# A change to a kernel

A Trainium2 kernel in Tile. Each change is traced through the code before it is run; then its result is given, and at the end why.

## The inputs

From the reference program:

~~~python
D_MODEL = 1024
BATCH = 1
SEQ = 256
DEPTH = 2
CHUNK = 128
EPS = 1e-6
A_GROUPS = 4
A_GROUP_DIM = 128
A_WIDTH = A_GROUPS * A_GROUP_DIM
B_HEADS = 4
B_KEY_DIM = 64
B_VAL_DIM = 128
B_QK_WIDTH = B_HEADS * B_KEY_DIM
B_V_WIDTH = B_HEADS * B_VAL_DIM
B_GATE_RANK = 16
B_GATE_NORMALIZER = 16.0
EVEN_SPLITS = (A_WIDTH, A_WIDTH, B_QK_WIDTH, B_QK_WIDTH, B_GATE_RANK, B_V_WIDTH, B_V_WIDTH)
EVEN_IN = sum(EVEN_SPLITS)
EVEN_MIX_WIDTH = A_WIDTH + B_V_WIDTH
C_HEADS = 16
C_HEAD_DIM = 64
C_WIDTH = C_HEADS * C_HEAD_DIM
ODD_SPLITS = (C_WIDTH, C_WIDTH, C_WIDTH, C_WIDTH, C_HEADS)
ODD_IN = sum(ODD_SPLITS)
D_FF_DENSE = 2816
N_EXPERTS = 8
TOP_K = 2
D_FF_EXPERT = 3584
N_EVEN = (DEPTH + 1) // 2
N_ODD = DEPTH // 2
kernel_name = "hybrid_gmlp_gla_fox_moe_trunk"
_drawn_inputs = setup_inputs
def setup_inputs(seed: int = 0) -> dict:
    key = jax.random.key(seed)
    ks = iter(jax.random.split(key, 32))
    f32 = jnp.float32
    def nrm(shape, scale):
        return jax.random.normal(next(ks), shape, f32) * scale
    def gain(shape):
        return 1.0 + 0.05 * jax.random.normal(next(ks), shape, f32)
    d = D_MODEL
    return {
        "x": jax.random.normal(next(ks), (BATCH, SEQ, d), f32),
        "even_norm_mix": gain((N_EVEN, d)),
        "even_w_in": nrm((N_EVEN, d, EVEN_IN), d ** -0.5),
        "even_gate_up": nrm((N_EVEN, B_GATE_RANK, B_QK_WIDTH), B_GATE_RANK ** -0.5),
        "even_gate_bias": nrm((N_EVEN, B_QK_WIDTH), 0.1),
        "even_w_s": nrm((N_EVEN, A_GROUPS, CHUNK, CHUNK), CHUNK ** -0.5),
        "even_b_s": 1.0 + 0.1 * jax.random.normal(next(ks), (N_EVEN, A_GROUPS, CHUNK), f32),
        "even_ln_g": gain((N_EVEN, A_WIDTH)),
        "even_ln_b": nrm((N_EVEN, A_WIDTH), 0.02),
        "even_head_g": gain((N_EVEN, B_HEADS, B_VAL_DIM)),
        "even_w_o": nrm((N_EVEN, EVEN_MIX_WIDTH, d), EVEN_MIX_WIDTH ** -0.5),
        "even_norm_ffn": gain((N_EVEN, d)),
        "even_ffn_w1": nrm((N_EVEN, d, D_FF_DENSE), d ** -0.5),
        "even_ffn_w3": nrm((N_EVEN, d, D_FF_DENSE), d ** -0.5),
        "even_ffn_w2": nrm((N_EVEN, D_FF_DENSE, d), D_FF_DENSE ** -0.5),
        "odd_norm_mix": gain((N_ODD, d)),
        "odd_w_in": nrm((N_ODD, d, ODD_IN), d ** -0.5),
        "odd_forget_bias": 2.0 + 0.5 * jax.random.normal(next(ks), (N_ODD, C_HEADS), f32),
        "odd_q_g": gain((N_ODD, C_HEAD_DIM)),
        "odd_k_g": gain((N_ODD, C_HEAD_DIM)),
        "odd_w_o": nrm((N_ODD, C_WIDTH, d), C_WIDTH ** -0.5),
        "odd_norm_ffn": gain((N_ODD, d)),
        "odd_router": nrm((N_ODD, d, N_EXPERTS), d ** -0.5),
        "odd_exp_w1": nrm((N_ODD, N_EXPERTS, d, D_FF_EXPERT), d ** -0.5),
        "odd_exp_w3": nrm((N_ODD, N_EXPERTS, d, D_FF_EXPERT), d ** -0.5),
        "odd_exp_w2": nrm((N_ODD, N_EXPERTS, D_FF_EXPERT, d), D_FF_EXPERT ** -0.5),
        "final_norm": gain((d,)),
    }
def setup_inputs(seed=0):
    import zlib
    import numpy as np
    out = dict(_drawn_inputs(seed))
    spreads = {}
    factors = {'even_ln_b': 3.491, 'odd_q_g': 4.599, 'odd_k_g': 4.676}
    for name, (base, spread) in spreads.items():
        noise = np.random.default_rng([zlib.crc32(name.encode()), seed]).standard_normal(out[name].shape)
        drawn = base * np.exp(spread * noise) if base else spread * noise
        out[name] = __import__('jax').numpy.asarray(drawn.astype(out[name].dtype))
    for name, factor in factors.items():
        out[name] = (out[name] * factor).astype(out[name].dtype)
    return out
~~~

## The kernel

This version passes the check below. Parts that the changes do not touch are left out, as marked.

~~~python
import numpy as np
from contextlib import ExitStack
import concourse.bass as bass
import concourse.tile as tile
from concourse import mybir
from concourse.bass import ds
F32 = mybir.dt.float32
F32R = mybir.dt.float32r
BF16 = mybir.dt.bfloat16
U32 = mybir.dt.uint32
I32 = mybir.dt.int32
AF = mybir.ActivationFunctionType
OP = mybir.AluOpType
AX = mybir.AxisListType
D = 1024
# ... lines 16 to 18 left out
ND = 4
LATE = (12, 3)
AT = 7
FL = 9
# ... lines 23 to 29 stand in the diff
    "even_w_in": ((1536, 128), (1024, 512), (512, 512), (1552, 512), (0, 512), (2064, 512)),
    "even_w_o": ((0, 512), (512, 512)),
    "even_ffn_w1": ((0, 256),) + tuple((c, 512) for c in range(256, 2816, 512)),
    "even_ffn_w3": ((0, 256),) + tuple((c, 512) for c in range(256, 2816, 512)),
# ... lines 34 to 53 left out
        tt = (r // m) * 2 * m + m + r % m
# ... lines 55 to 61 left out
def body(tc, A, out):
    nc = tc.nc
    V, S, T, G = nc.vector, nc.scalar, nc.tensor, nc.gpsimd
    ctx = ExitStack()
    with ctx:
        perm = ctx.enter_context(tc.tile_pool(name="perm", bufs=1))
        rawp = ctx.enter_context(tc.tile_pool(name="rawp", bufs=RAW_A))
        sp = ctx.enter_context(tc.tile_pool(name="sp", bufs=SPB))
        sm = ctx.enter_context(tc.tile_pool(name="sm", bufs=2))
# ... lines 71 to 74 left out
            return psum.tile([128, 512], F32, name="mm", tag=mm_tags[-1], bufs=1)
        def P_tr():
            return psum.tile([128, 512], F32, name="tr", tag="tr", bufs=2)
        def P_y():
            return psum.tile([128, 512], F32, name="y", tag="y", bufs=2)
        big = ctx.enter_context(tc.tile_pool(name="big", bufs=1))
# ... lines 81 to 90 left out
        small = perm.tile([128, 3], F32, name="small")
# ... lines 92 to 102 left out
        class Slot:
            def __init__(self, pool, tag):
                self.pool, self.tag = pool, tag
            def tile(self, shape, dtype, name, tag):
                return self.pool.tile(shape, dtype, name=name, tag=self.tag)
        raws = [rawp] * RAW_A
        count, once = [0], {}
# ... lines 110 to 114 left out
            r = src.tile([128, 2048], F32, name="raw", tag="raw")
# ... lines 116 to 141 left out
        def split(rs):
# ... lines 143 to 155 left out
        queue = {}
        def q(op, /, *a, **k):
            with ExitStack() as st:
                for i in queue.values():
                    st.enter_context(tc.issue_after(i))
                r = op(*a, **k)
            queue[r.ins.engine] = r.ins
            return r
# ... lines 164 to 188 left out
        def to_T(src, n, dst_h, dst_l, d0):
            pt = P_tr()
# ... lines 191 to 196 left out
        def rms(tt, g, after=None, h=None):
# ... lines 198 to 210 left out
        def first_norm(mx, src, wsrc):
# ... lines 212 to 217 left out
            raw = load(wsrc)[0]
            hT = tuple(perm.tile([128, 8, 256], F32R, name=n, tag=n) for n in ("hTh", "hTl"))
# ... lines 220 to 222 left out
            gp, pt = [P_y(), P_y()], {}
# ... lines 224 to 232 left out
            def turn(tt, c):
                pt[tt, c] = P_tr() if len(pt) < 2 else P_mm()
                for j in range(4):
                    q(T.transpose, pt[tt, c][:, j * 128:(j + 1) * 128],
                      h[tt][:, (c * 4 + j) * 128:(c * 4 + j + 1) * 128], ident)
            def part(tt, c, i):
                d = [t[:, c * 4:c * 4 + 4, tt * 128:(tt + 1) * 128] for t in hT]
                pv = pt[tt, c].rearrange("p (j t) -> p j t", j=4)
                if i:
                    q(V.tensor_sub, d[1], pv, d[0].bitcast(F32))
                else:
                    q(S.activation, d[0], pv, AF.Copy)
# ... lines 245 to 280 left out
        def norm_T(g):
            hh = perm.tile([128, 8, 256], F32R, name="hTh", tag="hTh")
            hl = perm.tile([128, 8, 256], F32R, name="hTl", tag="hTl")
# ... lines 284 to 310 left out
        def proj_T_g(aT, rs, sink, nb=4):
# ... lines 312 to 324 left out
        def drain(g):
            for _ in g:
                pass
        def weave(mains, side):
            wait = 0
            for m in mains:
                for _ in m:
                    while side is not None and wait <= 0:
                        wait = next(side, None)
                        if wait is None:
                            side = None
                    wait = (wait or 0) - 1
            if side is not None:
                drain(side)
        def proj(*a, **k):
            drain(proj_g(*a, **k))
        def proj_T(*a, **k):
            drain(proj_T_g(*a, **k))
        def logsig(pool, dst, z, n, bias=0.0):
# ... lines 344 to 365 left out
        def gated(ps1, ps3, n, pool=None):
            nonlocal last_silu
            s1 = (pool or sm).tile([128, 512], F32, name="s1", tag="s1", bufs=2)[:, :n]
            last_silu = S.activation(s1, ps1, AF.Silu)
            V.tensor_mul(s1, ps3, s1)
            return s1
        def dense_ffn(aT, fp, norm):
            w1, w3, w2 = "even_ffn_w1", "even_ffn_w3", A["even_ffn_w2"][0]
            F = w2.shape[0]
            fs = [(0, F % 512)] * (F % 512 > 0) + [(f0, 512) for f0 in range(F % 512, F, 512)]
            def turn(s1, n):
                res = []
                for tt in range(2):
                    fh = fp.tile([128, 4, 128], F32R, name="fh", tag="fh", bufs=2)
                    fl = fp.tile([128, 4, 128], F32R, name="fl", tag="fl", bufs=2)
                    to_T(s1[tt], n // 128, fh, fl, 0)
                    res.append((fh, fl))
                return res
# ... lines 384 to 397 left out
            prev = None
            for i, (f0, n) in enumerate(fs):
                p1, p3 = {}, {}
# ... lines 401 to 407 left out
                if prev is not None:
                    fT = turn(prev[0], prev[2])
                drain(g1)
                if prev is not None:
                    down(prev[1], prev[2], fT)
                drain(g3)
                prev = ([gated(p1[tt], p3[tt], n, fp) for tt in range(2)], f0, n)
            return down(prev[1], prev[2], turn(prev[0], prev[2]), norm)
        def even_mixer(mx):
# ... lines 417 to 458 left out
            drain(qk)
# ... lines 460 to 468 left out
            st = mx.tile([128, 2, 256], F32, name="state")
# ... lines 470 to 472 left out
            def linear_attention():
# ... lines 474 to 511 left out
                pt = P_tr()
# ... lines 513 to 572 left out
            def sink_v(tt, ps):
                gv = sm.tile([128, 512], F32, name="gv", tag="s1", bufs=2)
# ... lines 575 to 627 left out
        def odd_mixer(hT, mx, slots, dram):
# ... lines 629 to 638 left out
            def sink_qk(dst, scale, c):
                def f(tt, ps):
# ... lines 641 to 649 left out
                    def turn():
                        pt = P_tr()
                        for j in range(4):
                            T.transpose(pt[:, j * 128:(j + 1) * 128], n[:, j * 128:(j + 1) * 128], ident)
                        pv = pt.rearrange("p (j t) -> p j t", j=4)
                        dv = dst[:, c * 4:(c + 1) * 4, tt * 128:(tt + 1) * 128]
                        if scale is None:
                            S.activation(dv, pv, AF.Copy)
                        else:
                            V.tensor_scalar(dv, pv, scale, None, op0=OP.mult)
# ... lines 660 to 667 left out
            pt = P_tr()
# ... lines 669 to 702 left out
            rs = mx.tile([128, 2, 16], F32, name="rs", tag="sel")
            oall = slots[4].tile([128, 2, D], F32, name="oall", tag="raw")
            lp = slots[6].tile([128, 4, 512], F32, name="lp", tag="raw")
            turns = [0, 0]
# ... lines 707 to 731 left out
            def turn_p(lg):
                pt = P_tr()
# ... lines 734 to 739 left out
            def values(tt, hs, pT, po):
                for j, h in enumerate(hs):
                    for sb in range(tt + 1):
                        T.matmul(po[:, (h % 8) * 64:(h % 8 + 1) * 64],
                                 pT[:, (j * (tt + 1) + sb) * 128:(j * (tt + 1) + sb + 1) * 128],
                                 v[:, sb, h * 64:(h + 1) * 64], start=sb == 0, stop=sb == tt)
# ... lines 746 to 784 left out
            last = proj_g(hT, wcols(win, 3584, 512), sink_og(1), tt_outer=True)
# ... lines 786 to 796 left out
        def moe(mp):
            ew1, ew3, ew2 = (A[f"odd_exp_w{i}"] for i in (1, 3, 2))
            FC = ew1.shape[1]
            def w_of(e, f):
                return tuple(w[e, f].rearrange("p (k n) -> p k n", k=k)
                             for w, k in ((ew1, 8), (ew3, 8), (ew2, 4)))
# ... lines 803 to 807 left out
            hn = [sm.tile([128, D], F32, name="hn", tag="h") for _ in range(2)]
# ... lines 809 to 816 left out
            pos = mp.tile([128, 2, 8], F32, name="pos")
            pp = [P_y(), P_y()]
            iota = cst[:, C_IOTA:C_IOTA + 128]
            iota_s = cst[:, C_STRICT:C_STRICT + 128]
            first = w_of(0, 0)
            l1, l3 = load(first[0]), load(first[1])
            hT = (perm.tile([128, 8, 256], F32R, name="hTh", tag="hTh"),
                  perm.tile([128, 8, 256], F32R, name="hTl", tag="hTl"))
            ss = mp.tile([128, 2, 2], F32, name="ss2")
            rs = mp.tile([128, 2], F32, name="rs2")
            pt, pl = {}, {}
# ... lines 828 to 854 left out
            def hi_w(i):
                wh = sp.tile([128, 1024], F32R, name="wh", tag="wh").rearrange("p (k n) -> p k n", k=2)
                wl = sp.tile([128, 1024], F32R, name="wl", tag="wl").rearrange("p (k n) -> p k n", k=2)
                q(S.activation, wh, l1[i // 2][:, (i % 2) * 2:(i % 2) * 2 + 2], AF.Copy)
                w1.append((wh, wl))
            def lo_w(i):
                for j in range(2):
                    q(V.tensor_sub, w1[i][1][:, j], l1[i // 2][:, (i % 2) * 2 + j], w1[i][0][:, j].bitcast(F32))
# ... lines 863 to 869 left out
            def top(tt):
                yield q(V.tensor_reduce, lg[:, tt], pl[tt].rearrange("p (a e) -> p e a", a=2),
                        axis=AX.X, op=OP.add)
                yield q(V.max, v8[:, tt], lg[:, tt])
                yield q(V.max_index, i8[:, tt], v8[:, tt], lg[:, tt])
                yield q(V.tensor_copy, f8[:, tt], i8[:, tt, 0:2])
                yield q(V.tensor_scalar, oh[:, tt], iota_e, f8[:, tt, 0:1], None, op0=OP.is_equal)
                yield q(V.scalar_tensor_tensor, maskb[:, tt], iota_e, f8[:, tt, 1:2], oh[:, tt],
                        op0=OP.is_equal, op1=OP.add)
            def place(tt):
                if tt:
                    q(T.matmul, pp[1][:, 0:8], cb[:, 128:256], maskb[:, 0], start=True, stop=False)
                q(T.matmul, pp[tt][:, 0:8], cb[:, 0:128], maskb[:, tt], start=tt == 0, stop=True)
            def select(tt):
                yield q(V.scalar_tensor_tensor, mask[:, tt], iota_e, f8[:, tt, 1:2], oh[:, tt],
# ... lines 885 to 899 stand in the diff
                for k in range(ND):
                    a, w = tsl(hT, k, tt), [v[:, k % 2] for v in w1[k // 2]]
                    q(T.matmul, pl["d", tt], a[i == 1], w[i == 2], start=i + k == 0,
# ... lines 903 to 919 stand in the diff
            square(1, 0); hi_w(1)
            turn_h(0, 0); turn_h(0, 1)
            hi_h(0, 0); square(1, 1); hi_h(0, 1)
            dense(0, 0)
            lo_h(0, 0); rstd(1); lo_h(0, 1)
            dense(0, 1)
# ... lines 926 to 928 left out
            lo_w(1)
            dense(0, 2)
            hi_h(1, 0); hi_h(1, 1); lo_h(1, 0); lo_h(1, 1)
            drain(top(0))
            route(1, 0); route(1, 1)
            fs = big.tile([128, 2, 512], F32, name="fs", tag="b0")
            hi_d(0)
            place(0); dense(1, 0); dense(1, 1)
# ... lines 937 to 951 stand in the diff
                q(V.reciprocal, w1, w1)
                q(V.tensor_mul, ex, ex, w1)
                q(V.tensor_sub, gt, mask, oh)
                q(V.tensor_mul, gt, gt, ex[:, :, None].to_broadcast([128, 2, 8]))
                for tt in range(2):
                    q(V.scalar_tensor_tensor, gt[:, tt], oh[:, tt], w1[:, tt:tt + 1], gt[:, tt],
                      op0=OP.mult, op1=OP.add)
                pc = P_tr()[:, 0:8]
                for tt in range(2):
                    q(T.matmul, pc, cb[:, 128:256], maskb[:, tt], start=tt == 0, stop=tt == 1)
                B = [128, 8, 8]
                cnt, key, rank = (mp.tile([128, 8], F32, name=n) for n in ("cnt", "key", "rank"))
                t3, own = (cst[:, C_ONES + c:C_ONES + c + 64].rearrange("p (a b) -> p a b", a=8)
# ... lines 965 to 971 stand in the diff
                q(V.tensor_tensor, own, rank[:, None, :].to_broadcast(B), iota_e[:, :, None].to_broadcast(B),
                  op=OP.is_equal)
                def pick(dst, src):
                    q(V.tensor_mul, t3, own, src[:, None, :].to_broadcast(B))
                    q(V.tensor_reduce, dst, t3, axis=AX.X, op=OP.add)
                order = mp.tile([128, 8], F32, name="order")
                pick(order, iota_e)
                q(V.tensor_copy, oint, order)
                gr = mp.tile([128, 2, 8], F32, name="gr")
                for tt in range(2):
                    pick(posr[:, tt], pos[:, tt])
                    pick(gr[:, tt], gt[:, tt])
                q(S.activation, gs[:, :, :, 0], gr, AF.Copy)
                q(V.tensor_sub, gs[:, :, :, 1], gr, gs[:, :, :, 0].bitcast(F32))
                q(V.tensor_scalar, cap, rank, float(NB), -64.0, op0=OP.is_ge, op1=OP.mult)
                q(V.tensor_scalar, cap, cap, 128.0, None, op0=OP.add)
                left = mp.tile([128, 8], F32, name="left")
# ... lines 989 to 995 stand in the diff
            posr = mp.tile([128, 2, 8], F32, name="posr")
# ... lines 997 to 1003 stand in the diff
                    lo = mp.tile([128, D], F32R, name="lo")
                else:
                    t = mp.tile([128, 2, D], F32R, name="hl", tag="hl")
                    hi, lo = t[:, 0], t[:, 1]
                q(S.activation, hi, hn[tt], AF.Copy)
                q(V.tensor_sub, lo, hn[tt], hi.bitcast(F32))
                hp.append((hi, lo))
            def side_of(par):
                return [b[:, :, par * 128:(par + 1) * 128] for b in xb]
            class Job:
                def __init__(self, w_of, posm, gate, small=False):
                    self.w_of, self.posm, self.gate, self.small = w_of, posm, gate, small
                    self.mate = None
            def gather(jobs, iotas, par):
                n = len(jobs)
                sel = mp.tile([128, 2, 256], F32R, name="sel", tag="sel")
                for i, job in enumerate(jobs):
                    job.sel = sel[:, :, i * 128:(i + 1) * 128]
                    for tt in range(2):
                        q(V.tensor_scalar, job.sel[:, tt], iotas[i], job.posm[:, tt], None, op0=OP.is_equal)
                yield
                xh, xl = jobs[0].cur = side_of(par)
                if n == 2:
                    jobs[1].cur = few_at(0, 512, "xs").rearrange("p (k t) -> p k t", k=8)
                w = 128 * n
                m = 512 // w
                for k0 in range(0, 8, m):
                    pg = P_tr()
                    for k in range(k0, k0 + m):
                        for t in range(4):
                            q(T.matmul, pg[:, (k - k0) * w:(k - k0 + 1) * w],
                              hp[t % 2][t // 2][:, k * 128:(k + 1) * 128], sel[:, t % 2, 0:w], start=t == 0, stop=t == 3)
                    yield
                    pv = pg.rearrange("p (j t) -> p j t", j=m)
                    ks = slice(k0, k0 + m)
                    q(S.activation, xh[:, ks], pv[:, :, 0:128], AF.Copy)
                    q(V.tensor_sub, xl[:, ks], pv[:, :, 0:128], xh[:, ks].bitcast(F32))
                    if n == 2:
# ... lines 1042 to 1048 stand in the diff
                for tt in range(2):
                    q(T.matmul, pb[:, 256:258], job.sel[:, tt], job.gate[:, tt], start=tt == 0, stop=tt == 1)
                yield
                if job.small:
                    job.sT = few_at(1536, 256, "sT")
# ... lines 1054 to 1065 stand in the diff
                    job.yb = big.tile([128, 2, 2, 512], F32R, name="yb", tag="b0")
                    for c, y in enumerate(job.y):
                        q(S.activation, job.yb[:, 0, c], y, AF.Copy, scale=job.gv)
                        q(V.scalar_tensor_tensor, job.yb[:, 1, c], y, job.gv, job.yb[:, 0, c].bitcast(F32),
                          op0=OP.mult, op1=OP.subtract)
                        yield
            def spread(job, ps, c, tt):
                ts = slice(tt * 128, (tt + 1) * 128)
                if job.small:
                    r = slice(c * 64, c * 64 + 64)
                    q(T.matmul, ps, job.sT[r, ts], job.yb[r], start=True, stop=True)
                    return
                for i in range(2):
                    q(T.matmul, ps, job.sT[:, ts], job.yb[:, i, c], start=i == 0, stop=i == 1)
            def add_to(job, cs, tt):
                pss = [P_tr() if c else P_mm() for c in cs] if job.small else [P_mm()]
                for c, ps in zip(cs, pss):
                    spread(job, ps, c, tt)
                yield
                for c, ps in zip(cs, pss):
                    q(V.tensor_add, x[:, tt, half(c)], x[:, tt, half(c)], ps)
            def scatter(job):
                return [add_to(job, cs, tt) for cs in (((0, 1),) if job.small else ((0,), (1,)))
                        for tt in range(2)]
# ... lines 1090 to 1101 stand in the diff
                    if (kind, st) not in raw:
                        job, f = steps[st]
                        raw[kind, st] = load(job.w_of(f)["ACB".index(kind)], (kind, st) == ("B", n - 1))
                    src = raw[kind, st][j // 2]
                    m = src.shape[1] // 2
                    return src[:, (j % 2) * m:(j % 2 + 1) * m]
                def is_small(t):
                    return steps[t[1]][0].small
                def ahead():
                    while state["split"] < len(seq):
                        kind, st, j = t = seq[state["split"]]
                        if is_small(t):
                            if state["split"] >= state["mm"] + SMALL_AHEAD:
                                break
                            quarter_of(kind, st, j)
                            state["split"] += 1
                            continue
                        ready = sum(not is_small(u) for u in seq[state["mm"]:state["split"]])
                        if ready >= (SPB if state["mm"] < len(seq) - LATE[0] else LATE[1]):
                            break
                        state["split"] += 1
                        src = quarter_of(kind, st, j)
                        m = src.shape[1]
                        wh = sp.tile([128, 1024], F32R, name="wh", tag="wh").rearrange("p (k n) -> p k n", k=m)
                        wl = sp.tile([128, 1024], F32R, name="wl", tag="wl").rearrange("p (k n) -> p k n", k=m)
                        q(S.activation, wh, src, AF.Copy)
                        q(V.tensor_sub, wl, src, wh.bitcast(F32))
                        wq[kind, st, j] = (wh, wl)
                def quarter(kind, st, j, ps, a, start, stop):
                    job = steps[st][0]
                    if job.small:
# ... lines 1133 to 1142 left out
                        state["mm"] += 1
                        return
                    wh, wl = wq.pop((kind, st, j))
                    if kind == "B":
                        prods = [(c, j, w[:, 0, half(c)], i) for w, i in ((wh, 0), (wl, 0), (wh, 1))
                                 for c in range(2)]
                        if stop:
                            prods.sort(key=lambda t: t[0])
                    else:
                        prods = ([(0, 2 * j + m, wh[:, m], i) for m in range(2) for i in range(2)] +
                                 [(0, 2 * j + m, wl[:, m], 0) for m in range(2)])
                    for t, (c, k, w, i) in enumerate(prods):
                        of = [p[0] for p in prods]
                        q(T.matmul, ps[c], a[i][:, k], w, start=start and c not in of[:t],
# ... lines 1157 to 1174 stand in the diff
                        work = later if state["open"] or not urgent else urgent
                        if next(work[0], "end") is None:
                            state["open"] = work is later
                            return
                        if work is later:
                            work.pop(0)
                            if state["open"]:
                                state["open"] = False
                                return
                        else:
                            work.pop(0)
                def downs(st, fT):
                    job, f = steps[st]
                    if f == 0:
                        job.y = [psum.tile([128, 512], F32, name="ys", tag="m3", bufs=1)] if job.small \
                            else [P_y(), P_y()]
                    for j in range(4):
                        quarter("B", st, j, job.y, fT, f == 0 and j == 0, f == FC - 1 and j == 3)
                        yield j
                        ahead()
# ... lines 1195 to 1201 stand in the diff
                        if first and i == 0 and j < ND // 2:
                            if j:
# ... lines 1204 to 1260 stand in the diff
                    close(job)
                else:
                    drain(evict(job))
                    for g in scatter(job):
                        drain(g)
            def turn(s1, small, dst=None):
                pf = P_tr()
                m = 2 if small else 4
                for j in range(m):
                    q(T.transpose, pf[:, j * 128:(j + 1) * 128], s1[:, j * 128:(j + 1) * 128], ident)
                if small:
                    t = few_at(1024, 256, "fTs").rearrange("p (k t) -> p k t", k=4)
                    q(S.activation, t.rearrange("p (h c) t -> p c h t", h=2),
                      pf[:, 0:256].rearrange("p (c h t) -> p c h t", c=2, h=2), AF.Copy)
                    return t
                if dst is None:
                    t = sm.tile([128, 2, 4, 128], F32R, name="fT", tag="gain", bufs=1)
                    dst = t[:, 0], t[:, 1]
                pv = pf.rearrange("p (j t) -> p j t", j=4)
                q(S.activation, dst[0], pv, AF.Copy)
                q(V.tensor_sub, dst[1], pv, dst[0].bitcast(F32))
                return dst
            def close(job):
# ... lines 1284 to 1286 left out
                drain(evict(job))
# ... lines 1288 to 1295 left out
                def put(tt, c):
                    q(V.scalar_tensor_tensor, hf[:, tt, half(c)], x[:, tt, half(c)], rs[:, tt:tt + 1],
# ... lines 1298 to 1301 left out
            def dyn(reg):
                def w_at(f):
                    return tuple(w[ds(reg, 1), f].rearrange("e p (k n) -> p (e k) n", k=k)
                                 for w, k in ((ew1, 8), (ew3, 8), (ew2, 4)))
                return w_at
            def ranked(r):
                at = []
                def w_at(f):
                    if not at:
# ... lines 1311 to 1342 stand in the diff
                        ge = mp.tile([128, 2, 2], F32R, name="ge")
                        gf = gt[:, :, ds(ei, 1)]
                        S.activation(ge[:, :, 0:1], gf, AF.Copy)
# ... lines 1346 to 1354 stand in the diff
            g = raw_tile(1, D)[:, 0]
            nc.sync.dma_start(g, bcast(A["final_norm"], D))
            hf = raw_tile(2, D)
            after = None
# ... lines 1359 to 1362 left out
        with tc.tile_pool(name="mx", bufs=1) as mx:
            phase(*[extra(mx, f"w{i}") for i in range(SP_EVEN)])
            out_even = even_mixer(mx)
        with tc.tile_pool(name="fp", bufs=1) as fp:
            phase(*[extra(fp, f"w{i}") for i in range(SP_FFN)])
            hT = out_even(norm_T(gains[0]))
            gains.append(gain(A["odd_norm_mix"]))
            hT = dense_ffn(hT, fp, norm_T(gains[1]))
        with tc.tile_pool(name="mp", bufs=1) as mp, tc.tile_pool(name="rawq", bufs=1) as rawq, \
                tc.tile_pool(name="dram", bufs=1, space=bass.MemoryType.DRAM) as dram:
            slots = [Slot(rawq, f"r{i}") for i in range(RAW_B)]
            phase(extra(rawq, "r8"))
            with tc.issue_after(last_silu.ins):
                pre = S.preload_act_table_set("natural_log_exp_and_others")
            with tc.issue_after(pre.ins):
                odd_mixer(hT, mp, slots, dram)()
# ... lines 1379 to 1385 stand in the diff
    from concourse.bass_utils import run_bass_kernel_spmd as _run
    nc = _bacc.Bacc("TRN2", target_bir_lowering=False, num_devices=1,
                     dynamic_dma_scratch_size=2048)
    arrays, aps = {}, {}
    for n, a in inputs.items():
        if n == "even_w_s":
            n, a = "w_s_T", np.transpose(a[0], (0, 2, 1))
        if n in CHUNKS:
            for c0, w in CHUNKS[n]:
                arrays[f"{n}_{c0}"] = np.ascontiguousarray(tiled(a[0][:, c0:c0 + w]))
            if n == "odd_w_in":
                arrays["odd_w_f"] = np.ascontiguousarray(tiled(a[0][:, 4096:4112]))
            continue
# ... lines 1399 to 1403 left out
    small = np.zeros((128, 3), np.float32)
    small[:, 0] = np.tile(inputs["odd_q_g"][0], 2)
    small[:, 1] = np.tile(inputs["odd_k_g"][0], 2)
# ... lines 1407 to 1419 left out
~~~

## The check

Each version is built for the chip and then run in the instruction-level simulator with its race detector on. The run must end, and the outputs must be finite and agree with the reference within bounds. A version can fail by a data race, a semaphore race, a deadlock, NaN or inf, wrong values, a read of memory that it has not written, or a refusal by the build. The simulator fills memory that was never written with NaN and refuses most reads of bytes that still belong to an earlier tile. Tile gives a tile its slot at its first write; tiles of one tag take their slots in the order in which the code first writes them, while other ready work may be reordered; a deadlock over slots is found when the kernel is built.

## Change 1, to the kernel above

~~~diff
--- before.py
+++ after.py
@@ -23,7 +23,7 @@
 RAW_ORDER = (7, 0, 2, 1, 3, 6, 4, 5, 8)
 LEVELS = (64, 32, 16, 8, 4, 2, 1)
 C_TRI, C_STRICT, C_ONES, C_IOTA, C_EI, C_N = 0, 128, 256, 384, 512, 520
-NB = 5
+NB = 4
 SMALL_AHEAD = 8
 E_U, E_LM, E_N = 0, 1152, 1152 + 448
 CHUNKS = {
@@ -885,15 +885,16 @@
                         op0=OP.is_equal, op1=OP.add)
                 yield q(V.scalar_tensor_tensor, pos[:, tt], pp[tt][:, 0:8], 1.0, mask[:, tt],
                         op0=OP.add, op1=OP.mult)
-                yield q(V.tensor_scalar, sel0[:, tt], iota, pos[:, tt, 0:1], None, op0=OP.is_equal)
-            def collect(c):
-                pt["x", c] = P_tr()
-                for j in range(4):
-                    k = c * 4 + j
+                yield q(V.tensor_scalar, sel0[:, tt], iota_s, pos[:, tt, 0:1], None, op0=OP.is_equal)
+            def collect():
+                px = P_tr()
+                for k in range(8):
                     for tt in range(2):
-                        q(T.matmul, pt["x", c][:, j * 128:(j + 1) * 128],
-                          hn[tt][:, k * 128:(k + 1) * 128], sel0[:, tt].bitcast(F32),
-                          start=tt == 0, stop=tt == 1)
+                        q(T.matmul, px[:, k * 64:(k + 1) * 64], hn[tt][:, k * 128:(k + 1) * 128],
+                          sel0[:, tt, 0:64].bitcast(F32), start=tt == 0, stop=tt == 1)
+                xs = few_at(0, 512, "xs").rearrange("p (k t) -> p k t", k=8)
+                q(S.activation, xs, px.rearrange("p (k t) -> p k t", k=8), AF.Copy)
+                return xs
             def dense(tt, i):
                 if i == 0:
                     pl["d", tt] = P_mm()
@@ -903,17 +904,18 @@
                       stop=i == 2 and k == ND - 1)
             def hi_d(tt):
                 q(S.activation, fs[:, tt], pl["d", tt], AF.Copy)
-            def hi_x(c):
-                q(S.activation, xb[0][:, c * 4:c * 4 + 4, 0:128],
-                  pt["x", c].rearrange("p (j t) -> p j t", j=4), AF.Copy)
-            def lo_x(c):
-                q(V.tensor_sub, xb[1][:, c * 4:c * 4 + 4, 0:128],
-                  pt["x", c].rearrange("p (j t) -> p j t", j=4),
-                  xb[0][:, c * 4:c * 4 + 4, 0:128].bitcast(F32))
             ex = mp.tile([128, 2], F32, name="ex")
             def odds():
                 q(V.tensor_sub, ex, v8[:, :, 1], v8[:, :, 0])
                 q(S.activation, ex, ex, AF.Exp)
+            q(V.tensor_copy, iota_s[:, 0:64], iota[:, 0:64])
+            q(V.tensor_scalar, iota_s[:, 64:128], iota[:, 64:128], -64.0, None, op0=OP.add)
+            few = big.tile([128, 2048], F32, name="few", tag="b1")
+            turns = {}
+            def few_at(base, n, name):
+                turns[name] = 1 - turns.get(name, 1)
+                at = base + turns[name] * n
+                return few[:, at:at + n]
             sel0 = mp.tile([128, 2, 128], F32R, name="sel", tag="sel")
             square(0, 0); square(0, 1); rstd(0); scale(0, 0); scale(0, 1)
             hi_w(0); lo_w(0)
@@ -937,15 +939,15 @@
             other = select(0)
             for _ in top(1):
                 next(other, None)
-            place(1); dense(1, 2); hi_w(2)
+            place(1); dense(1, 2)
             drain(select(1))
             odds()
             xb = (perm.tile([128, 8, 256], F32R, name="xbh", tag="hTh"),
                   perm.tile([128, 8, 256], F32R, name="xbl", tag="hTl"))
             hi_d(1)
-            collect(0); collect(1)
-            hi_w(3); lo_w(2); hi_x(0); lo_w(3); hi_x(1); lo_x(0); lo_x(1)
-            cur0 = (xb[0][:, :, 0:128], xb[1][:, :, 0:128])
+            cur0 = collect()
+            xb = (perm.tile([128, 8, 256], F32R, name="xbh", tag="hTh"),
+                  perm.tile([128, 8, 256], F32R, name="xbl", tag="hTl"))
             def gates():
                 w1 = mp.tile([128, 2], F32, name="w1")
                 q(V.tensor_scalar, w1, ex, 1.0, None, op0=OP.add)
@@ -965,7 +967,7 @@
                            for c in (0, 64))
                 q(V.tensor_copy, cnt, pc)
                 q(V.scalar_tensor_tensor, key, cnt, 8.0, iota_e, op0=OP.mult, op1=OP.subtract)
-                q(V.tensor_scalar, key[:, 0:1], key[:, 0:1], 4096.0, None, op0=OP.add)
+                q(V.tensor_scalar, key[:, 0:1], key[:, 0:1], -4096.0, None, op0=OP.add)
                 q(V.tensor_tensor, t3, key[:, None, :].to_broadcast(B), key[:, :, None].to_broadcast(B),
                   op=OP.is_gt)
                 q(V.tensor_reduce, rank, t3, axis=AX.X, op=OP.add)
@@ -989,7 +991,9 @@
                 q(V.tensor_sub, left, cnt, cap)
                 cmax = mp.tile([128, 1], F32, name="cmax")
                 q(V.tensor_reduce, cmax, left, axis=AX.X, op=OP.max)
-                q(V.tensor_scalar, cmax, cmax, 128.0, None, op0=OP.add)
+                q(V.tensor_scalar, left, left, 256.0, None, op0=OP.add)
+                q(V.tensor_copy, lint, left)
+                q(V.tensor_scalar, cmax, cmax, 256.0, None, op0=OP.add)
                 q(V.tensor_copy, cint, cmax)
             gt = mp.tile([128, 2, 8], F32, name="gt")
             gs = mp.tile([128, 2, 8, 2], F32R, name="gs")
@@ -997,7 +1001,8 @@
             cap = mp.tile([128, 8], F32, name="cap")
             oint = mp.tile([128, 8], I32, name="oint")
             cint = mp.tile([128, 1], I32, name="cint")
-            hp = []
+            lint = mp.tile([128, 8], I32, name="lint")
+            hp, ybs = [], []
             def part(tt):
                 if tt:
                     hi = sm.tile([128, D], F32R, name="hi", tag="h")
@@ -1042,7 +1047,6 @@
                         q(S.activation, jobs[1].cur[:, ks], pv[:, :, 128:192], AF.Copy)
                     yield
             def back(job):
-                t = "S" if job.small else "B"
                 pb = P_tr()
                 for tt in range(2):
                     q(T.transpose, pb[:, tt * 128:(tt + 1) * 128], job.sel[:, tt].bitcast(F32), ident)
@@ -1054,12 +1058,14 @@
                 else:
                     job.sT = mp.tile([128, 256], F32R, name="sT", tag="sT", bufs=2)
                 q(S.activation, job.sT, pb[:, 0:256], AF.Copy)
-                job.gv = mp.tile([128, 1], F32, name="gv1", tag="gv" + t, bufs=2)
+                job.gv = mp.tile([128, 1], F32, name="gv1", tag="gvs" if job.small else "gvb", bufs=2)
                 q(V.tensor_reduce, job.gv, pb[:, 256:258], axis=AX.X, op=OP.add)
                 yield
             def evict(job):
                 if job.small:
-                    job.yb = sm.tile([128, 512], F32, name="ybs", tag="h")
+                    if not ybs:
+                        ybs.append(sm.tile([128, 512], F32, name="ybs", tag="h"))
+                    job.yb = ybs[0]
                     q(S.activation, job.yb, job.y[0], AF.Copy, scale=job.gv)
                     yield
                 else:
@@ -1090,12 +1096,21 @@
             def experts(steps, iota, first=False):
                 n = len(steps)
                 bigs = list(dict.fromkeys(job for job, f in steps if not job.small))
-                seq = []
-                for i in range(n + 1):
-                    for kind in "ABC" if i < n - 1 else "ACB":
-                        st = i - (kind == "B")
-                        if 0 <= st < n:
-                            seq += [(kind, st, j) for j in range(4)]
+                plan, due = [], {}
+                for i, (job, f) in enumerate(steps):
+                    m = job.small
+                    if i == n - 1:
+                        plan += [("A", i), ("C", i)] + [("B", d) for d in sorted(due.values())] + [("B", i)]
+                    elif i and steps[i - 1][0].small == m:
+                        plan += [("A", i), ("B", due[m]), ("C", i)]
+                    else:
+                        plan += ([("B", due[m])] if m and m in due else []) + [("A", i), ("C", i)]
+                        if m and False in due:
+                            plan.append(("B", due.pop(False)))
+                    due[m] = i
+                done = set()
+                plan = [p for p in plan if not (p in done or done.add(p))]
+                seq = [(kind, st, j) for kind, st in plan for j in range(4)]
                 raw, wq = {}, {}
                 state = {"split": 0, "mm": 0, "open": False}
                 def quarter_of(kind, st, j):
@@ -1157,18 +1172,15 @@
                           stop=stop and c not in of[t + 1:])
                     state["mm"] += 1
                 if first:
-                    for j in range(4):
+                    for j in range(2):
                         wq["A", 0, j] = w1[j]
-                    raw["C", 0] = l3
-                    state["split"] = 4
-                    state["mm"] = ND // 2
-                    ahead()
-                    state["mm"] = 0
-                    bigs[0].cur, bigs[0].sel = cur0, sel0
+                    raw["A", 0], raw["C", 0] = l1, l3
+                    state["split"] = 8
+                    steps[0][0].cur, steps[0][0].sel = cur0, sel0
                 else:
                     drain(gather(bigs[:1], [iota], 0))
                     ahead()
-                prev, pick, fT = None, None, None
+                prev, pick, fTs, s1s = None, None, {}, {}
                 urgent, later = [], []
                 def side():
                     while urgent or later:
@@ -1195,7 +1207,15 @@
                     if f == FC - 1 and st < n - 1:
                         urgent.append(evict(job))
                         later.extend(scatter(job))
-                for i in range(n):
+                def later_turn(j):
+                    nonlocal prev
+                    if prev is not None and j == 1:
+                        st, prev = prev, None
+                        dst = None
+                        if ("B", st - 1) in plan[-2:] and not steps[st][0].small:
+                            dst = [b[:, 0:4] for b in side_of(len(bigs) % 2)]
+                        fTs[st] = turn(s1s.pop(st), steps[st][0].small, dst)
+                def up(i):
                     job, f = steps[i]
                     p1 = P_mm()
                     for j in range(4):
@@ -1204,57 +1224,86 @@
                                 ahead()
                                 continue
                             for tt in range(2):
-                                q(T.matmul, p1, sel0[:, tt].bitcast(F32), fs[:, tt], start=tt == 0,
-                                  stop=False)
+                                for h in range(2):
+                                    q(T.matmul, p1[h * 64:h * 64 + 64, 0:256],
+                                      sel0[:, tt, h * 64:h * 64 + 64].bitcast(F32),
+                                      fs[:, tt, h * 256:(h + 1) * 256], start=tt == 0, stop=False)
                             state["mm"] += ND // 2
                             continue
                         quarter("A", i, j, [p1], job.cur, j == 0, j == 3)
-                        if j == (1 if job.small else 2) and prev is not None:
-                            fT = turn(prev, steps[i - 1][0].small)
+                        later_turn(j)
                         ahead()
                     s1 = sm.tile([128, 512], F32, name="s1", tag="s1", bufs=2)
                     if job.small:
                         s1 = s1[:, 0:256]
                         p1 = p1[:, 0:256]
                     q(S.activation, s1, p1, AF.Silu)
-                    if 0 < i < n - 1:
-                        drain(downs(i - 1, fT))
+                    s1s[i] = s1
+                def early(i, j):
+                    nonlocal pick, rear
+                    if i == 0 and j == 0:
+                        part(0)
+                    if i == 0 and j == 2:
+                        part(1)
+                    if i == 1 and j < 2:
+                        if j == 0:
+                            rear = back(steps[0][0])
+                        next(rear)
+                    if i == 1 and j == 2:
+                        pick = gather([bigs[0], bigs[0].mate], [iota, iota_s], 0)
+                    if (i == 1 and j > 1) or i == 2:
+                        next(pick, None)
+                def gated(i):
+                    nonlocal prev
+                    job, f = steps[i]
                     p3 = P_mm()
                     for j in range(4):
                         quarter("C", i, j, [p3], job.cur, j == 0, j == 3)
                         if j == 3:
-                            q(V.tensor_mul, s1, p3[:, 0:256] if job.small else p3, s1)
+                            q(V.tensor_mul, s1s[i], p3[:, 0:256] if job.small else p3, s1s[i])
+                            later_turn(1)
+                            prev = i
+                        else:
+                            later_turn(j)
                         ahead()
-                        if first and (i, j) in ((2, 2), (4, 0)):
-                            part(i // 2 - 1)
-                        if j < 2:
-                            if first and i == 2 and j == 0:
-                                gates()
+                        if j < 2 or j == 2 and state["open"]:
                             side()
-                        if job.small:
-                            continue
-                        if j < 2 and f in (1, 3):
-                            if j == 0:
-                                rear = back(job) if f == 3 else back(job.mate) if job.mate else iter(())
-                            next(rear, None)
-                        b = bigs.index(job)
-                        if b + 1 < len(bigs):
-                            if f == FC - 3 and j == 0:
-                                nx = [v for v in (bigs[b + 1], bigs[b + 1].mate) if v]
-                                pick = gather(nx, [iota, iota_s], (b + 1) % 2)
-                                next(pick)
-                                when = ((4, 2), (5, 0), (5, 1), (5, 2), (5, 3), (6, 0), (6, 1), (6, 2))
-                                if len(nx) == 1:
-                                    when = when[1:3] + when[5:7]
-                            if f > 3 and (f, j) in when:
-                                next(pick)
-                    prev = s1
-                    if i == n - 1:
-                        last = iter(()) if n == 1 else downs(i - 1, fT)
-                        for j in last:
-                            if j == 1:
-                                fT = turn(s1, job.small, [b[:, 0:4] for b in side_of(len(bigs) % 2)])
-                drain(downs(n - 1, fT))
+                        if first and i < 3:
+                            early(i, j)
+                        if not job.small:
+                            onward(job, f, j)
+                def onward(job, f, j):
+                    nonlocal pick, rear, when
+                    if j < 2 and f in (1, 3):
+                        if j == 0:
+                            rear = back(job) if f == 3 else back(job.mate) if job.mate else iter(())
+                        next(rear, None)
+                    b = bigs.index(job)
+                    if b + 1 < len(bigs):
+                        if f == FC - 3 and j == 0:
+                            nx = [v for v in (bigs[b + 1], bigs[b + 1].mate) if v]
+                            pick = gather(nx, [iota, iota_s], (b + 1) % 2)
+                            next(pick)
+                            when = ((4, 2), (5, 0), (5, 1), (5, 2), (5, 3), (6, 0), (6, 1), (6, 2))
+                            if len(nx) == 1:
+                                when = when[1:3] + when[5:7]
+                        if f > 3 and (f, j) in when:
+                            next(pick)
+                rear = when = None
+                if first:
+                    gates()
+                for kind, st in plan:
+                    if kind == "A":
+                        up(st)
+                    elif kind == "C":
+                        gated(st)
+                    else:
+                        if st == n - 1:
+                            later_turn(1)
+                        fT = fTs.pop(st)
+                        for j in downs(st, fT):
+                            later_turn(j)
+                job = steps[-1][0]
                 while urgent or later:
                     side()
                 if first:
@@ -1311,32 +1360,25 @@
                         at.append(dyn(nc.sync.value_load(oint[0:1, r:r + 1], min_val=0, max_val=7)))
                     return at[0](f)
                 return w_at
-            q(V.tensor_copy, iota_s[:, 0:64], iota[:, 0:64])
-            q(V.tensor_scalar, iota_s[:, 64:128], iota[:, 64:128], -64.0, None, op0=OP.add)
-            few = big.tile([128, 2048], F32, name="few", tag="b1")
-            turns = {}
-            def few_at(base, n, name):
-                turns[name] = 1 - turns.get(name, 1)
-                at = base + turns[name] * n
-                return few[:, at:at + n]
-            jobs = [Job(ranked(r) if r else lambda f: w_of(0, f), posr[:, :, r:r + 1], gs[:, :, r], r >= NB)
+            jobs = [Job(ranked(r) if r < 7 else lambda f: w_of(0, f), posr[:, :, r:r + 1], gs[:, :, r], r >= NB)
                     for r in range(8)]
-            for r in range(NB, 8):
-                jobs[r - NB + 1].mate = jobs[r]
-            steps = [(jobs[0], f) for f in range(FC)]
-            lane = [[(jobs[r], f) for r in rs for f in range(FC)] for rs in (range(1, NB), range(NB, 8))]
+            for r in range(3):
+                jobs[r].mate = jobs[NB + r]
+            lane = [[(jobs[r], f) for r in rs for f in range(FC)] for rs in (range(NB), (7, 4, 5, 6))]
+            steps = lane[1][:3]
+            rest = lane[1][3:]
             for i, st in enumerate(lane[0]):
                 steps.append(st)
-                while lane[1] and ((len(lane[0]) - 1) * (22 - len(lane[1])) <= 20 * (i + 1)
-                                   or i == len(lane[0]) - 1):
-                    steps.append(lane[1].pop(0))
+                while len(rest) > 25 - 25 * (i + 1) // 28:
+                    steps.append(rest.pop(0))
             mm_tags[:] = [t for t in mm_tags if t != "m3"]
             experts(steps, iota, True)
-            over = nc.values_load(cint[0:1, 0:1], min_val=0, max_val=320)
-            with tc.If(over > 128):
+            over = nc.values_load(cint[0:1, 0:1], min_val=0, max_val=512)
+            with tc.If(over > 256):
                 V.tensor_sub(pos, pos, cap[:, None, :].to_broadcast([128, 2, 8]))
-                for again in range(2):
-                    with tc.For_i(0, 8, 1) as ei:
+                with tc.For_i(0, 8, 1) as ei:
+                    more = nc.values_load(lint[0:1, ds(ei, 1)], min_val=0, max_val=512)
+                    with tc.If(more > 256):
                         queue.clear()
                         pe = mp.tile([128, 2, 1], F32, name="pe")
                         V.tensor_scalar(pe, pos[:, :, ds(ei, 1)], 1.0, None, op0=OP.mult)
@@ -1346,9 +1388,6 @@
                         V.tensor_sub(ge[:, :, 1:2], gf, ge[:, :, 0:1].bitcast(F32))
                         one = Job(dyn(ei), pe, ge)
                         experts([(one, f) for f in range(FC)], iota)
-                    if not again:
-                        queue.clear()
-                        V.tensor_scalar(pos, pos, -128.0, None, op0=OP.add)
                 final()
         osrc = out.rearrange("o (a p) d -> p (o a) d", p=128)
         def final():
@@ -1379,7 +1418,7 @@
             raws[:] = [slots[i] for i in RAW_ORDER[:3]] + [rawp] * 3 + [slots[i] for i in RAW_ORDER[3:6]] + \
                 [rawp] * 2 + [slots[i] for i in RAW_ORDER[6:]]
             count[0] = 0
-            once[5] = Slot(mp, "hl")
+            once[0] = Slot(mp, "hl")
             moe(mp)
 def kernel(**inputs):
     import concourse.bacc as _bacc
~~~

### Trace

Step 1. The diff, hunk by hunk.
- `NB` goes from 5 to 4.
- `sel0` is built from `iota_s`. `collect` becomes one `P_tr` bank, evicted into `few_at(0, 512, "xs")`.
- `hi_x`/`lo_x` go. The `iota_s` writes, `few` (tag b1) and `few_at` move up.
- `hi_w(2)`, `hi_w(3)`, `lo_w(2)`, `lo_w(3)` go. `xb` is made twice on tags hTh/hTl.
- The key of expert 0 gets -4096, so its rank is 7.
- `left` and `cmax` get +256; `lint` is new.
- `ybs` holds one tile of tag h; the `gv` tags become `gvs`/`gvb`.
- `experts` runs from `plan`, with `up`, `early`, `gated`, `onward` and `later_turn`.
- `jobs`, mates, lanes and steps are reordered. The overflow loop gets an inner `If` on `lint`.
- `once[0]` replaces `once[5]`.

Step 2. Is the new start of expert 0 legal? `iota_s` has two halves holding the same 64 values, so `sel0` columns 0:64 and 64:128 are the same selection. `collect` writes `px[:, k * 64:(k + 1) * 64]` for k = 0..7, which is 512 fp32 and one bank. Each k opens with `start=tt == 0` and closes before the next k opens. The PSUM page says that clearing bits leaves data intact, so earlier columns survive. The eviction writes 512 columns of `few`.

Step 3. Dense start in `up(0)`: `p1[h * 64:h * 64 + 64, 0:256]` takes 64 output partitions, at 0 and at 64. These are different quadrants, so h = 1 with `start` does not clear the bits of h = 0. The order tt0h0, tt0h1, tt1h0, tt1h1 is sound. Counter: j = 0 adds `ND // 2` = 2, j = 1 skips, and j = 2, 3 must add one each, giving 4. That agrees with `seq`.

Step 4. Counters and overflow. `cmax` is reduced from `left` before `left` gets +256, then gets its own +256; both thresholds are 256. `left` lies between 0 - 128 and 256 - 64 = 192, so the shifted range 128..448 fits 0..512. `lint` is created before `gates()` is called inside `experts`. One pass covers 128 further rows. Among ranks 4..6, 192 rows cannot be exceeded with 512 assignments in all. Expert 0 alone could exceed it, but only if far more than the average of 64 tokens chose it.

Step 5. Steps and plan. `lane[1]` is jobs 7, 4, 5, 6, with FC = 3584 / 512 = 7. So `steps[0:3]` is job 7 at f = 0, 1, 2, and `rest` has 25 entries. At i = 0 of `lane[0]` the bound is 25 - 0, so nothing is popped: steps[3] is (jobs[0], 0). At i = 1 the bound is 24 and one small step follows. At i = 27 the bound is 0 and `rest` empties.
The plan: i = 0 gives A0 C0; i = 1 gives A1 B0 C1; i = 2 gives A2 B1 C2. At i = 3 the step is big after a small one, so the else branch adds A3 C3, with no "B" first since m is False. A3 therefore follows C2 directly.

Step 6. Who fills the input of jobs[0] before A3? `bigs[0].cur` is no longer set from `cur0`; that now goes to `steps[0][0]`, which is job 7. The only writer is the generator from `pick = gather([bigs[0], bigs[0].mate], [iota, iota_s], 0)`, made in `early` at i = 1, j = 2. Is it run to its end?
Stops inside `gather` with n = 2: one `yield` after `sel`; w = 256, m = 2, so k0 = 0, 2, 4, 6, each with one `yield` after the matmuls and one after the evictions. That is 1 + 4 * 2 = 9 stops, and nine `next` calls are needed to reach the last eviction.
The steady path agrees: `onward` calls `next(pick)` once at f = 4, j = 0, and `when` has eight entries, nine in all.

Step 7. Calls in `early`: `if (i == 1 and j > 1) or i == 2: next(pick, None)`. `gated` calls `early(i, j)` once per j, and only for i < 3. i = 1 gives j = 2, 3; i = 2 gives j = 0, 1, 2, 3. Six calls:
1 `sel`; 2 matmuls k0 = 0; 3 evict 0:2; 4 matmuls k0 = 2; 5 evict 2:4; 6 matmuls k0 = 4.
Evicting 4:6, the matmuls of k0 = 6 and evicting 6:8 are left over.
Does anything else resume it? `up` has no call to `early`. `side()` walks only `urgent` and `later`. `onward` skips `next(pick)` until f > 3, and at f = 4, j = 0 it rebinds `pick` to the gather of jobs[1], so the old generator is dropped. Nothing drains it.

Step 8. The consumer. `up(3)` runs `quarter("A", 3, j, [p1], job.cur, ...)` for a big job, whose products use `a[i][:, k]` with k = 2j + m. j = 0 reads k = 0, 1 and j = 1 reads k = 2, 3, both written. j = 2 reads k = 4, 5 of `xh` and `xl`, which no instruction has written under that tile.
What lies there? The live `xb` is the second pair made on tags hTh/hTl; the first pair now has no writer. The bytes at k = 4..7 were last written as `hT` of this phase, an earlier tile of the same tag. The read is therefore of another tile's bytes, which the simulator refuses.

Step 9. The mate suffers too: `jobs[1].cur` in that gather is jobs[4]'s slice of `few`, columns 512:1024, with k = 4..7 unevicted. Job 4 starts only after the remaining four steps of job 7, later than A3.

Step 10. Remaining places. `sel` has one slot: `rear` finishes reading `sel0` at i = 1, j = 0, and the new `sel` is written at j = 2. `back` has two stops, both taken. `part(0)` and `part(1)` run at i = 0, before any gather matmul. Tag h: `hn` fills both slots, then `hi` and the single `ybs` follow, so `hi` is not displaced. The small branch of `quarter`, the body of `load` and any earlier use of tag b1 or `C_STRICT` are left out and stay undecided. The dropped PSUM tile of k0 = 4 has a writer and no reader, which alone hangs nothing.

Step 11. Weighing. The short count is fixed Python control flow, the same on every schedule: six resumptions against nine needed. The first consumer is A of step 3 at j = 2, reading the upper half of `xbh`/`xbl` over bytes left by `hT`. Wrong values would follow only if that read were let through. No printed line shows an earlier refusal or cycle. The forecast is a refused read of data that this tile never received.

Verdict before the run: it reads memory that it has not written, or goes out of bounds (chance of passing: 4 in 100).

### Result

The version read memory that it had not written, or went out of bounds.

~~~text
RuntimeError: Attempt to read data for sbuf tensor xbh_4050 (id: 568) accessed memory that's potentially conflicting with
  - hTh_3883 (line 823, 
~~~

## Trying a fix

Steps 7 and 8 found it: xbh_4050 is the second xbh, partly written; hTh_3883, made at line 823, left the rest. The message is cut after that line. Three further resumptions must come before A3. Likewise, job 6's gather overwrites job 4's xs before its last step, so pops move earlier.

~~~diff
--- before.py
+++ after.py
@@ -1253,5 +1253,6 @@
                         pick = gather([bigs[0], bigs[0].mate], [iota, iota_s], 0)
                     if (i == 1 and j > 1) or i == 2:
-                        next(pick, None)
+                        for _ in range(i):
+                            next(pick, None)
                 def gated(i):
                     nonlocal prev
@@ -1370,5 +1371,5 @@
             for i, st in enumerate(lane[0]):
                 steps.append(st)
-                while len(rest) > 25 - 25 * (i + 1) // 28:
+                while len(rest) > 25 - (25 * (i + 1) + 8) // 28:
                     steps.append(rest.pop(0))
             mm_tags[:] = [t for t in mm_tags if t != "m3"]
~~~

Two plus eight resumptions cover the nine stops, so all of `jobs[0].cur` and job 4's `xs` are written before A3. The offset 8 places job 4's last step after i = 11, since 308 // 28 is 11, ahead of job 6's first eviction at i = 12. The final step stays job 6. One small step now follows i = 0, which shifts the loads; the left-out `load` and small branch of `quarter` could still hide a fault. A pass is likelier than not. Chance of passing: 72 in 100.

The patched version passed the check.

The run confirms that the patched version passes; it was not run on a chip. The first hunk cures the fault, since the gather now ends before A3, and it gives up only some spacing between the gather's stages at i = 2. The pop offset changes the mix of steps from i = 0 on; no run tested either hunk alone, so the overwrite of job 4's `xs` rests on the code. The first `xb` pair, never written, could be removed.

## Why change 1 failed

The deciding rule, from the check as stated, is that the simulator refuses most reads of bytes that still belong to an earlier tile. Before the change `hi_x` and `lo_x` filled `xb` for the first job ahead of `experts`, and the loop in `experts` gave each later gather of two jobs its nine calls, as `onward` now does. That the refused reader is the matmul of A3 at j = 2 is likely, as no reading instruction is named. A chip would multiply old `hT` values in as expert input, by the code; not run.

The trace in hindsight. Steps 6 to 8 decided it, and the steps that carry the count hold. The patched version bears them out; step 9's unevicted half has the same cause and ends with it. Step 5 stopped its middle trips too early: in the failing version the eleventh entry of `rest` is popped only at i = 12, while the gather for job 6 evicts into job 4's `xs` slice during that big step. Job 4's last step would read overwritten input, which no run showed. Step 10 left the hidden lines on `load` and `C_STRICT` undecided.

To carry over. When a generator is moved to a new, shorter schedule, count its yields for the actual arguments against the `next` calls made before each consumer, and check that every write of what that consumer reads lies within them.
